# A change to a kernel

A Trainium2 kernel in Tile. Each change is traced through the code before it is run; then its result is given, and at the end why.

## The inputs

From the reference program:

~~~python
D_MODEL = 1024
BATCH = 1
SEQ = 512
DEPTH = 2
GRID_W = 64
CTX_LEN = 256
N_MIXERS = 2
N_MLA_LAYERS = (DEPTH + N_MIXERS - 1) // N_MIXERS
N_POOL_LAYERS = DEPTH // N_MIXERS
MLA_HEADS = 8
QK_NOPE_DIM = 128
QK_ROPE_DIM = 64
V_HEAD_DIM = 128
Q_LORA_RANK = 384
KV_LORA_RANK = 256
MLA_IN_DIM = Q_LORA_RANK + KV_LORA_RANK + QK_ROPE_DIM
ROPE_THETA = 10000.0
Q_BLOCK = 128
POOL_WINDOWS = (2, 4, 8, 16)
N_POOL_GROUPS = 4
POOL_GROUP_DIM = D_MODEL // N_POOL_GROUPS
PEER_HEADS = 8
PEER_N_KEYS = 128
PEER_N_EXPERTS = PEER_N_KEYS * PEER_N_KEYS
PEER_QUERY_DIM = 256
PEER_HALF = PEER_QUERY_DIM // 2
PEER_TOPK = 16
PEER_BLOCK = 128
LN_EPS = 1e-5
RMS_EPS = 1e-6
DEEPNORM_ALPHA = (2.0 * DEPTH) ** 0.25
DEEPNORM_BETA = (8.0 * DEPTH) ** -0.25
N_MOD = 6
kernel_name = "hybrid_mla_pool_peer_prefix_dit"
_drawn_inputs = setup_inputs
def setup_inputs(seed: int = 0) -> dict:
    key = jax.random.key(seed)
    ks = jax.random.split(key, 24)
    nrm = lambda k, shp, s: jax.random.normal(k, shp, jnp.float32) * s
    D = D_MODEL
    return {
        "x": nrm(ks[0], (BATCH, SEQ, D), 1.0),
        "c": nrm(ks[1], (BATCH, D), 1.0),
        "ctx": nrm(ks[2], (BATCH, CTX_LEN, D), 1.0),
        "c_ctx": nrm(ks[3], (D,), 1.0),
        "w_mod": nrm(ks[4], (DEPTH, D, N_MOD * D), 0.5 * D ** -0.5),
        "b_mod": nrm(ks[5], (DEPTH, N_MOD * D), 0.02),
        "ln_g": 1.0 + nrm(ks[6], (DEPTH, 2, D), 0.05),
        "ln_b": nrm(ks[7], (DEPTH, 2, D), 0.02),
        "mla_w_in": nrm(ks[8], (N_MLA_LAYERS, D, MLA_IN_DIM), D ** -0.5),
        "mla_q_norm": 1.0 + nrm(ks[9], (N_MLA_LAYERS, Q_LORA_RANK), 0.05),
        "mla_kv_norm": 1.0 + nrm(ks[10], (N_MLA_LAYERS, KV_LORA_RANK), 0.05),
        "mla_w_uq": nrm(ks[11], (N_MLA_LAYERS, Q_LORA_RANK, MLA_HEADS * (QK_NOPE_DIM + QK_ROPE_DIM)), Q_LORA_RANK ** -0.5),
        "mla_w_ukv": nrm(ks[12], (N_MLA_LAYERS, KV_LORA_RANK, MLA_HEADS * (QK_NOPE_DIM + V_HEAD_DIM)), KV_LORA_RANK ** -0.5),
        "mla_w_o": nrm(ks[13], (N_MLA_LAYERS, MLA_HEADS * V_HEAD_DIM, D), DEEPNORM_BETA * (MLA_HEADS * V_HEAD_DIM) ** -0.5),
        "pool_w_in": nrm(ks[14], (N_POOL_LAYERS, D, D), D ** -0.5),
        "pool_w_grp": nrm(ks[15], (N_POOL_LAYERS, N_POOL_GROUPS, POOL_GROUP_DIM, POOL_GROUP_DIM), POOL_GROUP_DIM ** -0.5),
        "pool_scale": 1.0 + nrm(ks[16], (N_POOL_LAYERS, D), 0.1),
        "pool_w_out": nrm(ks[17], (N_POOL_LAYERS, D, D), DEEPNORM_BETA * D ** -0.5),
        "peer_w_q": nrm(ks[18], (DEPTH, D, PEER_HEADS * PEER_QUERY_DIM), D ** -0.5),
        "peer_k1": nrm(ks[19], (DEPTH, PEER_HEADS, PEER_N_KEYS, PEER_HALF), PEER_HALF ** -0.5),
        "peer_k2": nrm(ks[20], (DEPTH, PEER_HEADS, PEER_N_KEYS, PEER_HALF), PEER_HALF ** -0.5),
        "peer_u": nrm(ks[21], (DEPTH, PEER_N_EXPERTS, D), D ** -0.5),
        "peer_v": nrm(ks[22], (DEPTH, PEER_N_EXPERTS, D), DEEPNORM_BETA),
    }
def setup_inputs(seed=0):
    import zlib
    import numpy as np
    out = dict(_drawn_inputs(seed))
    spreads = {}
    factors = {'ctx': 8.0,
     'c_ctx': 4.011,
     'b_mod': 3.244,
     'mla_q_norm': 8.0,
     'mla_kv_norm': 8.0,
     'mla_w_uq': 4.507,
     'pool_scale': 5.064}
    for name, (base, spread) in spreads.items():
        noise = np.random.default_rng([zlib.crc32(name.encode()), seed]).standard_normal(out[name].shape)
        drawn = base * np.exp(spread * noise) if base else spread * noise
        out[name] = __import__('jax').numpy.asarray(drawn.astype(out[name].dtype))
    for name, factor in factors.items():
        out[name] = (out[name] * factor).astype(out[name].dtype)
    return out
~~~

## The kernel

This version passes the check below. Parts that the changes do not touch are left out, as marked.

~~~python
import math
from contextlib import ExitStack
import numpy as np
import concourse.bass as bass
import concourse.tile as tile
from concourse import mybir
from concourse._compat import with_exitstack
from concourse.masks import make_identity
F32 = mybir.dt.float32
BF = mybir.dt.bfloat16
F16 = mybir.dt.float16
I32 = mybir.dt.int32
# ... lines 13 to 15 left out
OP = mybir.AluOpType
AX = mybir.AxisListType
PS = bass.MemoryType.PSUM
D = 1024
S = 512
C = 256
L = S + C
NT = S // 128
H = 8
DC = D // 128
QR, KR, RD = 384, 256, 64
# ... lines 27 to 32 left out
ND = 3
TD = ND * 128
GT = 16
GS = 32768.0
CUT = (0, 36, 82, 128)
# ... lines 38 to 43 left out
def body(ctx: ExitStack, tc, A):
    nc = tc.nc
    ctx.enter_context(tc.manual_schedule())
    const = ctx.enter_context(tc.tile_pool(name="const", bufs=1))
    small = ctx.enter_context(tc.tile_pool(name="small", bufs=4))
# ... lines 49 to 52 left out
    eps = const.tile([128, 3], F32, name="eps")
# ... lines 54 to 58 left out
    mcol = [const.tile([128, 6, DC], F32, name=f"mcol{l}") for l in range(2)]
# ... lines 60 to 63 left out
    class Pool:
        def __init__(self, name, side=None, **kw):
            self.cm = tc.tile_pool(name=name, bufs=1, **({"side": side} if side else {}), **kw)
            self.p = self.cm.__enter__()
        def tile(self, *a, **kw):
            return self.p.tile(*a, **kw)
        def close(self):
            self.cm.__exit__(None, None, None)
    def mm(out, lhsT, rhs, first, last):
        nc.tensor.matmul(out, lhsT, rhs, start=first, stop=last)
    def mm3(out, a, b, first, last):
        nc.tensor.matmul(out, a[0], b[0], start=first, stop=False)
        nc.tensor.matmul(out, a[0], b[1], start=False, stop=False)
        nc.tensor.matmul(out, a[1], b[0], start=False, stop=last)
# ... lines 78 to 90 left out
    def fold(i, l, s, ml, v):
        nc.vector.tensor_tensor(coef[:, i, 0, :], lncol[:, l, s, 0, :], mcol[ml][:, v + 1, :], op=OP.mult)
        nc.vector.tensor_tensor(coef[:, i, 1, :], lncol[:, l, s, 1, :], mcol[ml][:, v + 1, :], op=OP.mult)
        nc.vector.tensor_tensor(coef[:, i, 1, :], coef[:, i, 1, :], mcol[ml][:, v, :], op=OP.add)
# ... lines 95 to 98 left out
    def norm_end(wk, x, r):
        nc.vector.scalar_tensor_tensor(r, x, ALPHA, r, op0=OP.mult, op1=OP.add)
        st = small.tile([128, 2, 6], F32, name="st")
        for k in range(2):
            nc.vector.bn_stats(st[:, k, :], r[:, k * 512:(k + 1) * 512])
        mv = small.tile([128, 4], F32, name="mv")
# ... lines 105 to 108 left out
        nc.scalar.activation(r, r, AF.Identity, scale=mv[:, 2:3], bias=mv[:, 3:4])
# ... lines 110 to 115 left out
    def to_hT(psum, dst, xn, i):
        for half in range(2):
# ... lines 118 to 121 left out
            for k in range(4):
                c = half * 4 + k
                src = p[:, k * 128:(k + 1) * 128]
                if half:
                    nc.vector.tensor_scalar(dst[:, c, :], src, coef[:, i, 0, c:c + 1], coef[:, i, 1, c:c + 1],
                                            op0=OP.mult, op1=OP.add)
                else:
                    nc.scalar.activation(dst[:, c, :], src, AF.Identity, scale=coef[:, i, 0, c:c + 1],
                                         bias=coef[:, i, 1, c:c + 1])
    WQ = 3
    class Route:
        def __init__(self, l, side):
            self.l, self.side = l, side
            self.keep = Pool("keep", side=side)
            self.ids = self.keep.tile([128, 2, NT, H, TK], F32, name="ids")
            self.T = self.keep.tile([128, NT, H, TK], F32, name="T")
            self.pool = Pool("route", side=side)
            self.hT = self.pool.tile([128, DC, S], F32, name="h2T")
            self.kT = self.pool.tile([128, 2 * H, 128], F32, name="kT")
            self.wq = {}
        def fetch(self):
            for hh in range(WQ):
                self.load(hh)
            nc.sync.dma_start(self.kT, A["peer_k"][self.l])
        def begin(self, p):
            self.q = {}
            for n0, n1 in ((0, TD), (TD, S)):
                for hh in range(2):
# ... lines 150 to 152 left out
                    if n1 == S:
                        self.q_copy(hh, p[:, hh * 512:(hh + 1) * 512])
                yield
        def q_copy(self, hh, p):
            self.q[hh] = self.pool.tile([128, S], F32, name="qT", bufs=2)
            nc.scalar.copy(self.q[hh], p)
            self.load(hh + WQ)
        def load(self, hh):
            if hh < 2 * H:
                self.wq[hh] = self.pool.tile([128, DC, 128], F32, name="wq", bufs=WQ)
                nc.sync.dma_start(self.wq[hh], A["peer_w_q"][self.l, hh])
# ... lines 164 to 172 stand in the diff
            return w
        def dot(w, s, dst, keep=False):
            o = w
            if keep:
                o = m1.tile([128, D], F32, name="mscr")
            nc.vector.scalar_tensor_tensor(o, w, 1.0, s, op0=OP.mult, op1=OP.mult, accum_out=dst)
        qg = m1.tile([128, 3], F32, name="qg")
        kg = m1.tile([128, 2], F32, name="kg")
        rope = m1.tile([128, 2, NT, 32], F32, name="rope")
        m2 = Pool("m2")
        cqT = [m2.tile([128, 3, S], R32, name=f"cqT{k}") for k in range(2)]
        ckvT = [m2.tile([128, 2, L], R32, name=f"ckvT{k}") for k in range(2)]
        krH = m2.tile([128, L], R32, name="krH")
        krS = m2.tile([128, L], R32, name="krS")
        qrH = m2.tile([128, H, S], R32, name="qrH")
# ... lines 188 to 195 stand in the diff
        vwh = [wv.tile([128, 2, D], R32, name=f"vw{k}") for k in range(2)]
        rwh = [wv.tile([128, 3, 512], R32, name=f"rw{k}") for k in range(2)]
        ss = wv.tile([128, 2, L // 128], F32, name="ss")
        mv = wv.tile([128, L // 128, 2], F32, name="zmv")
# ... lines 200 to 209 stand in the diff
                return
            w0, w1 = first if c == 0 else (mod_load(0, 0, c), mod_load(0, 1, c))
            h_ = zp.tile([128, L], F32, name="hz", bufs=3)
            nc.sync.dma_start(h_[:, :S], A["xT"][:, c, :])
            wi = zp.tile([128, 704], F32, name="wi", bufs=4)
            nc.sync.dma_start(wi, A["mla_w_in"][c * 128:(c + 1) * 128, :])
            if c == 0:
                nc.sync.dma_start(sc_x, bcast(A["c_ctx"], D))
            nc.sync.dma_start(h_[:, S:], A["ctxT"][:, c, :])
            ld[c] = (w0, w1, h_, wi)
        nc.sync.dma_start(sc_c, bcast(A["c"], D))
        first = [mod_load(0, v, 0) for v in range(2)]
        nc.sync.dma_start(bm, A["b_mod"])
        nc.scalar.activation(sc_c, sc_c, AF.Silu)
        z_load(0)
        nc.sync.dma_start(qg, A["mla_q_norm"])
        nc.sync.dma_start(kg, A["mla_kv_norm"])
        nc.sync.dma_start(rope, A["rope"])
        z_load(1)
        for c in range(DC):
            w0, w1, h_, wi = ld.pop(c)
            for v, w in ((0, w0), (1, w1)):
                dot(w, sc_c, mcol[0][:, v, c:c + 1], keep=True)
            if c:
                for v, w in ((0, w0), (1, w1)):
                    dot(w, sc_x, mctx[:, v, c:c + 1])
            z_load(c + 2)
            if c == 2:
                nc.sync.dma_start(vw, A["w_v"])
                nc.sync.dma_start(rw, A["w_qr"])
# ... lines 240 to 243 left out
            if c == 0:
                for v in (1, 4):
                    nc.vector.tensor_scalar(bm[:, :, v, :], bm[:, :, v, :], 1.0, None, op0=OP.add)
            nc.vector.tensor_tensor(mcol[0][:, 0:2, c], mcol[0][:, 0:2, c], bm[:, 0, 0:2, c], op=OP.add)
            nc.scalar.activation(h_[:, :S], h_[:, :S], AF.Identity, scale=mcol[0][:, 1, c:c + 1],
                                 bias=mcol[0][:, 0, c:c + 1])
            if c == 0:
                nc.scalar.activation(sc_x, sc_x, AF.Silu)
                for v, w in ((0, w0), (1, w1)):
                    dot(w, sc_x, mctx[:, v, c:c + 1])
            nc.vector.tensor_tensor(mctx[:, :, c], mctx[:, :, c], bm[:, 0, 0:2, c], op=OP.add)
            nc.scalar.activation(h_[:, S:], h_[:, S:], AF.Identity, scale=mctx[:, 1, c:c + 1],
                                 bias=mctx[:, 0, c:c + 1])
            f, e = c == 0, c == DC - 1
            def ctx_part():
                for t in range(2):
                    mm(zC[t][:, :320], h_[:, S + t * 128:S + (t + 1) * 128], wi[:, QR:], f, e)
            if c:
                ctx_part()
            for t in range(NT):
                ht = h_[:, t * 128:(t + 1) * 128]
                mm(zA[t], ht, wi[:, :512], f, e)
                nc.tensor.matmul(zB[t // 2][:, t % 2 * 256:t % 2 * 256 + 192], ht, wi[:, 512:],
# ... lines 267 to 269 left out
        zp.close()
        nc.scalar.activation(eps[:, 2:3], eps[:, 1:2], AF.Sqrt)
        wp = Pool("mw")
        zs, krs = {}, {}
        def rotate(dst, src, t, heads):
            cos = rope[:, 0, t, None, :].to_broadcast([128, heads, 32])
            sin = rope[:, 1, t, None, :].to_broadcast([128, heads, 32])
            s1, s2 = src[:, :, :32], src[:, :, 32:]
            tmp = wp.tile([128, 4, H, 32], F32, name="rtmp", bufs=2)
            t1, t2, t3, t4 = [tmp[:, k, :heads, :] for k in range(4)]
            nc.vector.tensor_tensor(t1, s1, cos, op=OP.mult)
            nc.vector.tensor_tensor(t2, s2, sin, op=OP.mult)
            nc.vector.tensor_tensor(t3, s1, sin, op=OP.mult)
            nc.vector.tensor_tensor(t4, s2, cos, op=OP.mult)
            nc.vector.tensor_tensor(dst[:, :, :32], t1, t2, op=OP.subtract)
# ... lines 285 to 323 stand in the diff
            if gain is None:
                w = slice(col, col + n)
                nc.scalar.copy(krH[:, w], p[:, :n])
                nc.scalar.copy(krS[:64, w], p[:64, :n])
                nc.vector.tensor_tensor(krS[64:, w], p[64:, :n], krH[64:, w].bitcast(F32), op=OP.subtract)
            else:
# ... lines 330 to 345 stand in the diff
                w = m2.tile([128, 5, 128], F32, name="hw", bufs=2)
                nc.sync.dma_start(w, A["w_head"][h])
                hraw[h] = w
        def head_split(h):
            if h < H:
                hw[h] = [m2.tile([128, 5, 128], R32, name=f"hw{k}") for k in range(2)]
                split(hw[h][0], hw[h][1], hraw.pop(h))
                head_load(h + 2)
        def project(h, part, p):
            w = hw[h]
            if part == 0:
                qk[h] = ([m2.tile([128, S], R32, name=f"qn{k}", bufs=2) for k in range(2)],
                         [m2.tile([128, L], R32, name=f"kn{k}", bufs=2) for k in range(2)])
                for k in range(3):
                    mm3(p, [w[0][:, k], w[1][:, k]], [cqT[0][:, k], cqT[1][:, k]], k == 0, k == 2)
                split(qk[h][0][0], qk[h][0][1], p)
            else:
                c = slice(0, 512) if part == 1 else slice(512, L)
                n = c.stop - c.start
                for k in range(2):
                    mm3(p[:, :n], [w[0][:, 3 + k], w[1][:, 3 + k]], [ckvT[0][:, k, c], ckvT[1][:, k, c]],
                        k == 0, k == 1)
                split(qk[h][1][0][:, c], qk[h][1][1][:, c], p[:, :n])
# ... lines 369 to 380 stand in the diff
                dot(w, sc_c, mcol[l][:, v, ch:ch + 1])
# ... lines 382 to 395 stand in the diff
            for k in range(3):
                mm3(p, [x[:, k, t * 128:(t + 1) * 128] for x in cqT], [x[:, k, :] for x in rwh], k == 0, k == 2)
            qr = qrs[t] = wp.tile([128, H, 2, RD], F32, name="qr", bufs=2)
            rotate(qr[:, :, 0, :], p.rearrange("p (h e) -> p h e", h=H), t, H)
            nc.scalar.copy(qr[:, :, 1, :], qr[:, :, 0, :])
        def q_turn(t):
            qr = qrs.pop(t)
            ts = slice(t * 128, (t + 1) * 128)
            for part in range(2):
                p = bank()
                for k in range(4):
                    nc.tensor.transpose(p[:, k * 128:(k + 1) * 128],
                                        qr[:, 4 * part + k].rearrange("p a b -> p (a b)"), ident)
                p = p.rearrange("p (a b) -> p a b", a=4)
                q = qrH[:, 4 * part:4 * part + 4, ts]
                nc.scalar.copy(q, p)
# ... lines 412 to 435 stand in the diff
        mO = Pool("mO", side="right")
        wo = {}
        def wo_load(h):
            if h < H:
                wo[h] = mO.tile([128, D], F32, name="wo", bufs=4)
                nc.sync.dma_start(wo[h], A["mla_w_o"][h * 128:(h + 1) * 128, :])
        O = mO.tile([128, NT, D], F32, name="O")
        at = Pool("att")
        pa = Pool("psT", space=PS)
        steps = [(h, t) for h in range(H) for t in range(NT)]
        Sx, Px, PTx, sums = {}, {}, {}, {}
        def scores(i):
            h, t = steps[i]
            tok = slice(t * 128, (t + 1) * 128)
# ... lines 450 to 452 left out
            for n0, n1 in ((0, 512), (512, L)):
                mm3(p[:, n0:n1], [x[:, tok] for x in q], [x[:, n0:n1] for x in k], True, False)
                mm(p[:, n0:n1], qrH[:, h, tok], krS[:, n0:n1], False, False)
                mm(p[:, n0:n1], qrL[r0:r0 + 64, h // 2, tok], krH[r0:r0 + 64, n0:n1], False, True)
            mx = sums[i] = small.tile([128, 4], F32, name="mx", bufs=6)
            nc.vector.reduce_max(mx[:, 0:1], p[:, :L], axis=AX.X)
            nc.vector.tensor_scalar(mx[:, 1:2], mx[:, 0:1], -scale, None, op0=OP.mult)
            Sx[i] = p
        def soft(i):
            p, mx = Sx.pop(i), sums[i]
            P = Px[i] = at.tile([128, L], F32, name="P", bufs=3)
            nc.scalar.activation(P, p[:, :L], AF.Exp, scale=scale, bias=mx[:, 1:2], accum_out=mx[:, 2:3])
        def turn_p(i):
            P = Px.pop(i)
# ... lines 467 to 470 left out
            nc.scalar.copy(PT.rearrange("p a b -> p (a b)"), pt[:, :L])
        def weigh(i):
            h, t = steps[i]
            PT, mx = PTx.pop(i), sums.pop(i)
# ... lines 475 to 477 left out
            nc.vector.reciprocal(mx[:, 3:4], mx[:, 2:3])
            nc.scalar.activation(O[:, t, h * 128:(h + 1) * 128], po, AF.Copy, scale=mx[:, 3:4])
        def projection(j):
            h, part = divmod(j + 1, 4)
            if part < 3 and h + 1 < H:
                project(h + 1, part, pa.tile([128, 512], F32, name="qk"))
        projection(-1)
# ... lines 485 to 491 stand in the diff
                scores(i + 2)
            projection(i)
            weigh(i)
            if i + 2 < len(steps):
                soft(i + 2)
            if t == 2:
# ... lines 498 to 515 stand in the diff
        m1.close()
        rt = Route(0, "left")
        wk = Pool("mn", side="right")
        pw = Pool("psW", space=PS)
        grow = wk.tile([128, D], F32, name="grow")
# ... lines 521 to 531 stand in the diff
        tr = PT_()
        OT = {}
        def o_turn(t):
            OT[t] = [wk.tile([128, H, 128], R32, name=f"OT{k}", bufs=2) for k in range(2)]
            for half in range(2):
                p = tr.tile([128, 512], F32, name="tr")
                for k in range(4):
# ... lines 539 to 542 left out
        woh = [[wk.tile([128, D], R32, name=f"wo{k}{h}") for k in range(2)] for h in range(H)]
        def y_tile(t):
            y = pw.tile([128, 1024], F32, name="y", bufs=2)
            for h in range(H):
                if t == 0:
                    split(woh[h][0], woh[h][1], wo.pop(h))
                    wo_load(h + 4)
                for half in range(2):
                    w = slice(half * 512, (half + 1) * 512)
                    mm3(y[:, w], [x[:, h, :] for x in OT[t]], [x[:, w] for x in woh[h]], h == 0, h == H - 1)
            return y
        def y_norm(t, y):
            r = norm_begin(wk, y, grow)
            xn[t] = norm_end(wk, xr[t], r)
            affine(wk, xn[t], ln, x_mid[0][:, t, :], (nc.gpsimd, nc.gpsimd))
        o_turn(0)
# ... lines 559 to 575 stand in the diff
        next(start)
# ... lines 577 to 582 stand in the diff
        win = [rows_at(c, 1)[:, 0, :] for c in range(DC)]
        hf = {3: fin.hf}
        z = fin.flat[:, :NT * D].rearrange("p (t d) -> p t d", t=NT)
        band = fin.flat[:, NT * D:NT * D + 4 * 3 * 144].rearrange("p (g v n) -> p g v n", g=4, v=3)
        nc.sync.dma_start(band, A["band"])
        fin.rest()
        pw = Pool("psP", space=PS)
        class TR:
            def tile(self, shape, dt, name):
                return pw.tile(shape, dt, name="tr", bufs=2)
        tr = TR()
        zp = Pool("pmZ", side="right")
        wh, hq = {}, {}
# ... lines 596 to 599 left out
        def z_tile(t, hook):
            if t == 3:
                ps = [pu.tile([128, 512], F32, name=n) for n in ("pA", "pG")]
            else:
                p = pw.tile([128, 1024], F32, name="y", bufs=2)
                ps = [p[:, :512], p[:, 512:]]
            h_ = hf.pop(t)
            hh = hq.pop(t, None)
            for c in range(DC):
# ... lines 609 to 611 left out
                if k >= 0 and k not in wh:
                    wh[k] = halves(win[k], f"w{k}", 1)
                for half in range(2):
                    w = slice(half * 512, (half + 1) * 512)
                    if t == 3:
                        mm(ps[half], h_[:, c, :], win[c][:, w], c == 0, c == DC - 1)
                    else:
                        mm3(ps[half], [x[:, c * 128:(c + 1) * 128] for x in hh], [x[:, w] for x in wh[c]],
                            c == 0, c == DC - 1)
            for half in range(2):
                nc.scalar.copy(z[:, t, half * 512:(half + 1) * 512], ps[half])
        order = (3, 0, 1, 2)
        for i, t in enumerate(order):
            if i + 1 < NT:
                xn = fin.tile(order[i + 1])
            def hook():
                if i + 1 < NT:
                    h_ = hf[order[i + 1]] = rows_at(8 + (i + 1) % 2, 1)[:, 0, :].rearrange("p (c n) -> p c n", c=DC)
# ... lines 630 to 665 left out
        wk = Pool("pn", side="left")
        grow = wk.tile([128, D], F32, name="grow")
        ln = wk.tile([128, 2, D], F32, name="ln")
        load_ln(ln, 1, 0)
        xr = {}
        def x_load(t):
            if t < NT:
                xr[t] = wk.tile([128, D], F32, name="xr", bufs=2)
                nc.sync.dma_start(xr[t], x_out[:, t, :])
# ... lines 675 to 729 left out
    def peer(rt):
# ... lines 731 to 751 left out
        NB = 128
        PRE = NS - CUT[1]
        LEAD = 3
        GEND = 120
        seq = [("U", b, k) for b in range(PRE + 2) for k in range(2)]
# ... lines 757 to 761 left out
        pos_of = {k: i for i, k in enumerate(seq)}
        raw, HL = {}, {}
        st = {"fetch": 0, "prep": 0}
# ... lines 765 to 772 left out
        def prep(n):
            while st["prep"] < min(n, len(seq)):
                i = st["prep"]
                r = raw.pop(i)
                h_ = d1.tile([128, 512], R32, name="hi", bufs=5)
                l_ = d1.tile([128, 512], R32, name="lo", bufs=5)
                split(h_, l_, r)
                HL[i] = (h_, l_)
                st["prep"] += 1
        gel, WHL, Wt = {}, {}, {}
# ... lines 783 to 800 left out
        V, I, Ib, later = {}, {}, {}, []
# ... lines 802 to 919 left out
        nc.vector.reciprocal(sm, sm)
        nc.vector.tensor_tensor(gate, gate, sm[:, :, :, None].to_broadcast([128, NT, H, TK]), op=OP.mult)
        later.pop(0)()
        u_next(2)
        def route(t):
# ... lines 925 to 927 left out
            if t < ND:
                ts = slice(t * 128, (t + 1) * 128)
# ... lines 930 to 932 left out
                nc.scalar.copy(I1T[:, ts], p[:, 128:256])
                nc.scalar.activation(gT[:, 0, ts], p[:, 0:128], AF.Copy, scale=GS)
                nc.vector.scalar_tensor_tensor(gT[:, 1, ts], p[:, 0:128], GS, gT[:, 0, ts], op0=OP.mult,
                                               op1=OP.subtract)
                nc.scalar.copy(I2T[:, ts], p[:, 256:384])
            else:
                nc.gpsimd.tensor_scalar(r, i2, 128.0, float(l * NEXP), op0=OP.mult, op1=OP.add)
                nc.gpsimd.tensor_tensor(r, r, i1, op=OP.add)
# ... lines 941 to 944 left out
        qp.close()
        rt.pool.close()
        rt.keep.close()
        psA.close()
        d2 = Pool("dense2", side=Y)
        psAcc = Pool("psAcc", space=PS)
        acc = [psAcc.tile([128, 2, 512], F32, name=f"acc{t}") for t in range(ND)]
        def w_mul(b):
            Wt[b] = d2.tile([128, TD], F32, name="W", bufs=2)
            nc.vector.tensor_tensor(Wt[b], gel.pop(b), ring[:, b % NS, :], op=OP.mult)
        def w_hi(b):
            wh = d2.tile([128, TD], R32, name="WH", bufs=3)
            nc.scalar.copy(wh, Wt[b])
            WHL[b] = [wh]
        def w_lo(b):
            wl = d2.tile([128, TD], R32, name="WL", bufs=3)
# ... lines 961 to 974 stand in the diff
                prep(i + 4)
                h_, l_ = HL.pop(i)
                for t in range(ND):
                    ts = slice(t * 128, (t + 1) * 128)
                    mm3(acc[t][:, k, :], (wh[:, ts], wl[:, ts]), (h_, l_), b == 0, False)
                if k == 0 and hook:
                    hook()
        NG = TD // GT
        oh = {}
        def g_oh(c, g):
            ts, n = slice(g * GT, (g + 1) * GT), CUT[c + 1] - CUT[c]
            o1 = d2.tile([128, 128, GT], F16, name="oh1", bufs=2)
            nc.vector.tensor_tensor(o1, I1T[:, None, ts].to_broadcast([128, 128, GT]), rep, op=OP.is_equal)
            eq = d2.tile([128, CMAX, GT], F16, name="eq2", bufs=1)[:, :n]
            nc.vector.tensor_tensor(eq, I2T[:, None, ts].to_broadcast([128, n, GT]), rep[:, CUT[c]:CUT[c + 1], :],
                                    op=OP.is_equal)
            o2 = d2.tile([128, 2, CMAX, GT], F16, name="oh2", bufs=2)[:, :, :n]
            nc.vector.tensor_tensor(o2, eq[:, None].to_broadcast([128, 2, n, GT]),
                                    gT[:, :, None, ts].to_broadcast([128, 2, n, GT]), op=OP.mult)
            oh[c, g] = (o1, o2)
        def g_mm(c, g, half):
            lo, hi = CUT[c], CUT[c + 1]
            o1, o2 = oh[c, g] if half == 0 else oh.pop((c, g))
            if c == 0:
                j = 2 * g + half
                p = acc[j % ND][:, j // ND % 2, :]
# ... lines 1001 to 1006 left out
            ts = slice(g * GT + half * GT // 2, g * GT + (half + 1) * GT // 2)
            wrap = (lo // NS + 1) * NS
            for a, b in ((lo, min(hi, wrap)), (wrap, hi)):
                if a < b:
                    nc.scalar.activation(ring[:, a % NS:a % NS + b - a, ts],
                                         p[:, :, a - lo:b - lo].rearrange("p t i -> p i t"), AF.Copy, scale=1 / GS)
# ... lines 1013 to 1035 left out
        for _ in pipe:
# ... lines 1037 to 1050 left out
        def g_step():
# ... lines 1052 to 1054 left out
            if i < NSEL:
                nc.vector.scalar_tensor_tensor(r, r, 1.0, h2g, op0=OP.mult, op1=OP.mult,
                                               accum_out=aa[:, i:i + 1])
                if i == NSEL - 1:
                    nc.scalar.activation(wa, aa, AF.Gelu)
                    nc.vector.tensor_tensor(wa, wa, ga, op=OP.mult)
                    accg.append(pp.tile([128, D], F32, name="accg", tag="ga"))
            elif i == NSEL:
                nc.vector.tensor_scalar(accg[0], r, wa[:, 0:1], None, op0=OP.mult)
            else:
                k = i - NSEL
                nc.vector.scalar_tensor_tensor(accg[0], r, wa[:, k:k + 1], accg[0], op0=OP.mult, op1=OP.add)
            step["i"] += 1
        def rows_at(i, n):
            return flat[:, 16 * TD + i * D:16 * TD + (i + n) * D].rearrange("p (a b) -> p a b", a=n)
        class Fin:
            def __init__(self):
                self.dG, self.psU, self.flat, self.rows_at = dG, psU, flat, rows_at
                self.wk = Pool("fin", side=X)
                self.grow = rows_at(12, 1)[:, 0, :]
                self.ln = rows_at(10, 2)
                self.n = 0
                load_ln(self.ln, l, 1)
# ... lines 1078 to 1080 left out
                row_form(self, self.grow, mcol[l][:, 5, :])
            def tile(self, *a, **kw):
                if len(a) > 1:
                    return psU.tile([128, 512], F32, name="pG")
                return self.norm(*a)
            def load(self, t):
                self.x[t] = rows_at(13 + self.n % 2 if l == 0 else self.n, 1)[:, 0, :]
                self.n += 1
                nc.sync.dma_start(self.x[t], x_mid[l][:, t, :])
            def norm(self, t):
                xn = norm_end(self.wk, self.x.pop(t), self.r.pop(t))
                if l == 0:
# ... lines 1093 to 1095 left out
                    affine(self.wk, xn, self.ln, x_out[:, t, :], (nc.gpsimd, nc.gpsimd))
                else:
                    affine(self.wk, xn, self.ln, A["out"][t * 128:(t + 1) * 128, :], (nc.gpsimd, nc.gpsimd))
                return xn
            def finish(self):
                v = {}
                def begin(t):
                    r = self.r[t] = self.wk.tile([128, D], F32, name="nr", bufs=3)
                    v[t] = small.tile([128, 6], F32, name="fv")
                    nc.vector.tensor_tensor(r, acc[t].rearrange("p a b -> p (a b)"), self.grow, op=OP.mult)
                    nc.vector.scalar_tensor_tensor(r, self.x.pop(t), ALPHA, r, op0=OP.mult, op1=OP.add,
                                                   accum_out=v[t][:, 0:1])
                    nc.vector.tensor_scalar(v[t][:, 1:2], v[t][:, 0:1], -1.0 / D, None, op0=OP.mult)
# ... lines 1109 to 1124 stand in the diff
                    nc.vector.reciprocal(v[t][:, 4:5], v[t][:, 3:4])
                    for half in range(2):
                        w = slice(half * 512, (half + 1) * 512)
# ... lines 1128 to 1140 stand in the diff
                self.xn = self.norm(3)
            def turn(self):
                if l == 0:
                    self.hf = rows_at(8, 1)[:, 0, :].rearrange("p (c n) -> p c n", c=DC)
                    to_hT(self, self.hf, self.xn, 1)
            def rest(self):
                for t in range(ND):
                    self.r[t] = norm_begin(self.wk, acc[t].rearrange("p a b -> p (a b)"), self.grow)
                psAcc.close()
            def close(self):
                self.wk.close()
# ... lines 1152 to 1158 left out
        count = [0] * NB
# ... lines 1160 to 1164 left out
        for b in range(NB):
            if b in burst:
                c0, b0, done = CUT[burst[b]] - 2, b, 0
            todo = 0
            if count[b]:
                todo = 2 * NG * (b + 1 - b0) // (c0 - b0) - done
                done += todo
# ... lines 1172 to 1177 left out
            if b + 2 < NB:
                w_hi(b + 2)
            if PRE + 2 <= u < NB:
                u_block(u, hook)
            if b + 2 < NB:
# ... lines 1183 to 1185 left out
            while left[0]:
# ... lines 1187 to 1215 left out
def _constants():
    n_freq = RD // 4
    row = np.repeat(np.arange(S // 64), 64).astype(np.float32)
    col = np.tile(np.arange(64), S // 64).astype(np.float32)
# ... lines 1220 to 1235 left out
def kernel(**inputs):
# ... lines 1237 to 1275 left out
    A = {n: nc.dram_tensor(f"in_{n}_dram", a.shape, mybir.dt.from_np(a.dtype), kind="ExternalInput").ap()
         for n, a in arrays.items()}
    A["peer_v"] = A["peer_v_rows"].rearrange("(l b p) d -> l b p d", l=2, b=128)
    A["out"] = nc.dram_tensor("out_0_dram", (S, D), F32, kind="ExternalOutput").ap()
# ... lines 1280 to 1283 left out
~~~

## The check

Each version is built for the chip and then run in the instruction-level simulator with its race detector on. The run must end, and the outputs must be finite and agree with the reference within bounds. A version can fail by a data race, a semaphore race, a deadlock, NaN or inf, wrong values, a read of memory that it has not written, or a refusal by the build. The simulator fills memory that was never written with NaN and refuses most reads of bytes that still belong to an earlier tile. Tile gives a tile its slot at its first write; tiles of one tag take their slots in the order in which the code first writes them, while other ready work may be reordered; a deadlock over slots is found when the kernel is built.

## Change 1, to the kernel above

~~~diff
--- before.py
+++ after.py
@@ -164,9 +164,10 @@
     def mla():
         scale = DK ** -0.5
         m1 = Pool("m1")
-        sc_c = m1.tile([128, D], F32, name="sc_c")
+        ml = Pool("ml", side="right")
+        sc_c = ml.tile([128, D], F32, name="sc_c")
         sc_x = m1.tile([128, D], F32, name="sc_x")
-        bm = m1.tile([128, 2, 6, DC], F32, name="bm")
+        bm = ml.tile([128, 2, 6, DC], F32, name="bm")
         def mod_load(l, v, ch):
             w = m1.tile([128, D], F32, name="wmod", bufs=4)
             nc.sync.dma_start(w, A["w_mod"][l, v, ch])
@@ -188,8 +189,8 @@
         qrL = m2.tile([128, 4, S], R32, name="qrL")
         vt = m2.tile([128, L // 128, D], F32, name="vt")
         ps = Pool("psZ", space=PS)
-        def bank():
-            return ps.tile([128, 512], F32, name="b", bufs=8)
+        def bank(side=False):
+            return ps.tile([128, 512], F32, name="c" if side else "b", bufs=2 if side else 6)
         wv = Pool("mv")
         vw = vt[:, 4:6, :]
         rw = vt[:, 2:4, :].rearrange("p a b -> p (a b)")[:, :3 * 512].rearrange("p (a b) -> p a b", a=3)
@@ -200,10 +201,12 @@
         zst = [wv.tile([128, 2, 6], F32, name=f"zst{k}") for k in range(2)]
         junk = wv.tile([128, QR], F32, name="junq")
         nc.vector.memset(ss[:, 0, :], 1.0)
+        zside = [wv.tile([128, 640], F32, name=f"zn{k}") for k in range(2)]
+        kside = [wv.tile([128, 2, RD], F32, name=f"kr{k}") for k in range(2)]
         zp = Pool("z")
         zA = [bank() for _ in range(NT)]
         zB = [bank() for _ in range(NT // 2)]
-        zC = [bank() for _ in range(2)]
+        zC = [bank(True) for _ in range(2)]
         ld = {}
         def z_load(c):
             if c >= DC:
@@ -285,39 +288,8 @@
             nc.vector.tensor_tensor(dst[:, :, 32:], t3, t4, op=OP.add)
         parts = {}
         order = (4, 5, 0, 1, 2, 3)
-        for t in order:
-            if t < NT:
-                b = zB[t // 2][:, t % 2 * 256:t % 2 * 256 + 192]
-                parts[t] = [zA[t][:, QR:512], b[:, :128], b[:, 128:]]
-            else:
-                b = zC[t - NT]
-                parts[t] = [b[:, :128], b[:, 128:256], b[:, 256:320]]
-            st = zst[t % 2]
-            for k in range(2):
-                nc.vector.bn_stats(st[:, k, :], parts[t][k])
-            nc.vector.bn_aggr(mv[:, t, :], st)
-            if t < NT:
-                nc.scalar.activation(junk, zA[t][:, :QR], AF.Square, scale=QR ** -0.5, accum_out=ss[:, 0, t:t + 1])
-        nc.vector.tensor_tensor(ss[:, 1, :], mv[:, :, 0], mv[:, :, 0], op=OP.mult)
-        nc.vector.tensor_tensor(ss[:, 1, :], ss[:, 1, :], mv[:, :, 1], op=OP.add)
-        nc.scalar.activation(ss[:, 0:2, :], ss[:, 0:2, :], AF.Sqrt, bias=eps[:, 1:2])
-        nc.vector.reciprocal(ss[:, 0:2, :], ss[:, 0:2, :])
-        for t in order:
-            z = zs[t] = wp.tile([128, 640], F32, name="zn", bufs=6)
-            for k in range(2):
-                nc.vector.tensor_scalar(z[:, QR + k * 128:QR + (k + 1) * 128], parts[t][k], ss[:, 1, t:t + 1], None,
-                                        op0=OP.mult)
-            if t < NT:
-                nc.scalar.activation(z[:, :QR], zA[t][:, :QR], AF.Copy, scale=ss[:, 0, t:t + 1])
-        for t in order:
-            kr = krs[t] = wp.tile([128, 2, RD], F32, name="kr", bufs=6)
-            if t < NT:
-                rotate(kr[:, 0:1, :], parts[t][2][:, None, :], t, 1)
-            else:
-                nc.scalar.copy(kr[:, 0, :], parts[t][2])
-            nc.scalar.copy(kr[:, 1, :], kr[:, 0, :])
         def turn(dst, col, tiles, src, gain):
-            p = bank()
+            p = bank(tiles[0] >= NT)
             n = len(tiles) * 128
             for i, t in enumerate(tiles):
                 nc.tensor.transpose(p[:, i * 128:(i + 1) * 128], src(t), ident)
@@ -330,16 +302,6 @@
                 nc.scalar.activation(dst[0][:, col:col + n], p[:, :n], AF.Copy, scale=gain)
                 nc.vector.scalar_tensor_tensor(dst[1][:, col:col + n], p[:, :n], gain,
                                                dst[0][:, col:col + n].bitcast(F32), op0=OP.mult, op1=OP.subtract)
-        both = (((4, 5), S), ((0, 1, 2, 3), 0))
-        for tiles, col in both:
-            for k in range(2):
-                turn([ckvT[0][:, k], ckvT[1][:, k]], col, tiles,
-                     lambda t: zs[t][:, QR + k * 128:QR + (k + 1) * 128], kg[:, k:k + 1])
-        for k in range(3):
-            turn([cqT[0][:, k], cqT[1][:, k]], 0, (0, 1, 2, 3), lambda t: zs[t][:, k * 128:(k + 1) * 128],
-                 qg[:, k:k + 1])
-        for tiles, col in both:
-            turn(None, col, tiles, lambda t: krs[t].rearrange("p a b -> p (a b)"), None)
         hraw, hw, qk = {}, {}, {}
         def head_load(h):
             if h < H:
@@ -369,12 +331,26 @@
         head_load(0)
         head_load(1)
         units = [(0, v, ch) for v in (2, 3, 4, 5) for ch in range(DC)] + \
-                [(1, v, ch) for v in range(6) for ch in range(DC)]
+                [(1, v, ch) for v in range(4) for ch in range(DC)]
         queue = []
         def unit_load():
             if units:
                 u = units.pop(0)
                 queue.append((u, mod_load(*u)))
+        late = [(v, ch) for v in (4, 5) for ch in range(DC)]
+        lateq = []
+        def late_load():
+            if late:
+                v, ch = late.pop(0)
+                w = mO.tile([128, D], F32, name="wo", bufs=4)
+                nc.sync.dma_start(w, A["w_mod"][1, v, ch])
+                lateq.append((v, ch, w))
+        def late_unit(n):
+            for _ in range(n):
+                if lateq:
+                    v, ch, w = lateq.pop(0)
+                    dot(w, sc_c, mcol[1][:, v, ch:ch + 1])
+                    late_load()
         def unit():
             if queue:
                 (l, v, ch), w = queue.pop(0)
@@ -382,14 +358,63 @@
                 unit_load()
         for _ in range(3):
             unit_load()
-        def v_tile(t):
+        def v_tile(t, n=1, side=False):
             for half in range(2):
-                p = bank()
+                p = bank(side)
                 for k in range(2):
                     a = [x[:, k, t * 128:(t + 1) * 128] for x in ckvT]
                     mm3(p, a, [x[:, k, half * 512:(half + 1) * 512] for x in vwh], k == 0, k == 1)
                 nc.scalar.copy(vt[:, t, half * 512:(half + 1) * 512], p)
-                unit()
+                for _ in range(n):
+                    unit()
+        for tiles in ((4, 5), (0, 1, 2, 3)):
+            for t in tiles:
+                if t < NT:
+                    b = zB[t // 2][:, t % 2 * 256:t % 2 * 256 + 192]
+                    parts[t] = [zA[t][:, QR:512], b[:, :128], b[:, 128:]]
+                else:
+                    b = zC[t - NT]
+                    parts[t] = [b[:, :128], b[:, 128:256], b[:, 256:320]]
+                st = zst[t % 2]
+                for k in range(2):
+                    nc.vector.bn_stats(st[:, k, :], parts[t][k])
+                nc.vector.bn_aggr(mv[:, t, :], st)
+                if t < NT:
+                    nc.scalar.activation(junk, zA[t][:, :QR], AF.Square, scale=QR ** -0.5,
+                                         accum_out=ss[:, 0, t:t + 1])
+            if tiles[0] == 0:
+                v_tile(4, 0, True)
+            w = slice(tiles[0], tiles[-1] + 1)
+            nc.vector.tensor_tensor(ss[:, 1, w], mv[:, w, 0], mv[:, w, 0], op=OP.mult)
+            nc.vector.tensor_tensor(ss[:, 1, w], ss[:, 1, w], mv[:, w, 1], op=OP.add)
+            nc.scalar.activation(ss[:, 0:2, w], ss[:, 0:2, w], AF.Sqrt, bias=eps[:, 1:2])
+            nc.vector.reciprocal(ss[:, 0:2, w], ss[:, 0:2, w])
+            for t in tiles:
+                z = zs[t] = wp.tile([128, 640], F32, name="zn", bufs=4) if t < NT else zside[t - NT]
+                for k in range(2):
+                    nc.vector.tensor_scalar(z[:, QR + k * 128:QR + (k + 1) * 128], parts[t][k], ss[:, 1, t:t + 1],
+                                            None, op0=OP.mult)
+                if t < NT:
+                    nc.scalar.activation(z[:, :QR], zA[t][:, :QR], AF.Copy, scale=ss[:, 0, t:t + 1])
+            if tiles[0] == 0:
+                v_tile(5, 0, True)
+            for t in tiles:
+                kr = krs[t] = wp.tile([128, 2, RD], F32, name="kr", bufs=4) if t < NT else kside[t - NT]
+                if t < NT:
+                    rotate(kr[:, 0:1, :], parts[t][2][:, None, :], t, 1)
+                else:
+                    nc.scalar.copy(kr[:, 0, :], parts[t][2])
+                nc.scalar.copy(kr[:, 1, :], kr[:, 0, :])
+            col = S if tiles[0] >= NT else 0
+            for k in range(2):
+                turn([ckvT[0][:, k], ckvT[1][:, k]], col, tiles,
+                     lambda t: zs[t][:, QR + k * 128:QR + (k + 1) * 128], kg[:, k:k + 1])
+        both = (((4, 5), S), ((0, 1, 2, 3), 0))
+        for k in range(3):
+            turn([cqT[0][:, k], cqT[1][:, k]], 0, (0, 1, 2, 3), lambda t: zs[t][:, k * 128:(k + 1) * 128],
+                 qg[:, k:k + 1])
+        for tiles, col in both:
+            turn(None, col, tiles, lambda t: krs[t].rearrange("p a b -> p (a b)"), None)
         qrs = {}
         def q_rope(t):
             p = bank()
@@ -412,24 +437,29 @@
                 for r, w in ((0, slice(0, 64)), (1, slice(64, 128))):
                     nc.vector.tensor_tensor(qrL[w, 2 * part:2 * part + 2, ts], p[w, r::2, :],
                                             q[w, r::2, :].bitcast(F32), op=OP.subtract)
+        def units_(n):
+            for _ in range(n):
+                unit()
         q_rope(0)
-        v_tile(0)
+        head_split(0)
+        v_tile(0, 0)
         q_rope(1)
         q_turn(0)
-        v_tile(1)
+        units_(2)
+        v_tile(1, 0)
         q_rope(2)
         q_turn(1)
-        v_tile(2)
+        units_(2)
+        v_tile(2, 0)
         q_rope(3)
         q_turn(2)
-        head_split(0)
-        v_tile(3)
+        units_(2)
+        v_tile(3, 0)
         q_turn(3)
+        units_(0)
         for part in range(3):
             project(0, part, bank())
         head_split(1)
-        v_tile(4)
-        v_tile(5)
         wp.close()
         wv.close()
         ps.close()
@@ -485,7 +515,7 @@
         for i in range(2):
             scores(i)
             soft(i)
-        done = 12
+        done = 6
         for i, (h, t) in enumerate(steps):
             turn_p(i)
             if i + 2 < len(steps):
@@ -498,18 +528,17 @@
                 head_split(h + 2)
             if 6 <= i < 10:
                 wo_load(i - 6)
-            want = 12 + min(68, (i + 1) * 68 // 30)
+            want = 6 + min(58, (i + 1) * 58 // 30)
             while done < want:
                 unit()
                 done += 1
         while queue:
             unit()
         for l in range(2):
-            v = slice(2, 6) if l == 0 else slice(0, 6)
+            v = slice(2, 6) if l == 0 else slice(0, 4)
             nc.vector.tensor_tensor(mcol[l][:, v, :], mcol[l][:, v, :], bm[:, l, v, :], op=OP.add)
         fold(0, 0, 0, 0, 3)
         fold(1, 0, 1, 1, 0)
-        fold(2, 1, 0, 1, 3)
         pa.close()
         at.close()
         m2.close()
@@ -521,11 +550,12 @@
         ln = wk.tile([128, 2, D], F32, name="ln")
         load_ln(ln, 0, 0)
         xr = {}
-        for t in range(NT):
-            xr[t] = wk.tile([128, D], F32, name="xr", bufs=3)
-            nc.sync.dma_start(xr[t], A["x"][t * 128:(t + 1) * 128, :])
-            if t == 2:
-                break
+        def x_load(t):
+            if t < NT:
+                xr[t] = wk.tile([128, D], F32, name="xr", bufs=2)
+                nc.sync.dma_start(xr[t], A["x"][t * 128:(t + 1) * 128, :])
+        x_load(0)
+        x_load(1)
         class PT_:
             def tile(self, shape, dt, name):
                 return pw.tile(shape, dt, name="tr", bufs=4)
@@ -559,17 +589,23 @@
         for t in range(NT):
             if t + 1 < NT:
                 o_turn(t + 1)
+            if t:
+                late_unit(1)
             if t == 0:
                 row_form(tr, grow, mcol[0][:, 2, :])
             y = y_tile(t)
             if t == 0:
                 rt.fetch()
-            if t == 1:
-                xr[3] = wk.tile([128, D], F32, name="xr", bufs=3)
-                nc.sync.dma_start(xr[3], A["x"][3 * 128:, :])
+                for _ in range(4):
+                    late_load()
             if t:
                 to_hT(tr, rt.hT[:, :, (t - 1) * 128:t * 128], xn[t - 1], 0)
+                late_unit(5)
             y_norm(t, y)
+            x_load(t + 2)
+        v = slice(4, 6)
+        nc.vector.tensor_tensor(mcol[1][:, v, :], mcol[1][:, v, :], bm[:, 1, v, :], op=OP.add)
+        fold(2, 1, 0, 1, 3)
         start = rt.begin(pw.tile([128, 1024], F32, name="y", bufs=2))
         next(start)
         to_hT(tr, rt.hT[:, :, 3 * 128:], xn[3], 0)
@@ -577,6 +613,7 @@
         pw.close()
         wk.close()
         mO.close()
+        ml.close()
         return rt
     def pool_mixer(fin):
         dG, pu, rows_at = fin.dG, fin.psU, fin.rows_at
@@ -961,14 +998,18 @@
             nc.vector.tensor_tensor(wl, Wt.pop(b), WHL[b][0].bitcast(F32), op=OP.subtract)
             WHL[b].append(wl)
         def v_block(b, hook=None):
-            wh, wl = WHL.pop(b)
+            if b == NB - 2:
+                return
             if b == NB - 1:
-                v = [HL.pop(pos_of["V", b, k]) for k in range(2)]
+                prep(len(seq))
+                w = [(c, WHL.pop(c), [HL.pop(pos_of["V", c, k]) for k in range(2)]) for c in (b - 1, b)]
                 for t in range(ND):
                     ts = slice(t * 128, (t + 1) * 128)
                     for k in range(2):
-                        mm3(acc[t][:, k, :], (wh[:, ts], wl[:, ts]), v[k], False, True)
+                        for c, (wh, wl), v in w:
+                            mm3(acc[t][:, k, :], (wh[:, ts], wl[:, ts]), v[k], False, c == b)
                 return
+            wh, wl = WHL.pop(b)
             for k in range(2):
                 i = pos_of["V", b, k]
                 fetch(i + 6)
@@ -1109,16 +1150,15 @@
                     nc.scalar.activation(rows_at(4, 1)[:, 0, :], r, AF.Square, bias=v[t][:, 1:2],
                                          accum_out=v[t][:, 2:3])
                     nc.scalar.activation(v[t][:, 3:4], v[t][:, 2:3], AF.Sqrt, scale=1.0 / D, bias=eps[:, 0:1])
-                def rstd(t):
+                def end(t):
+                    r, o = self.r[t], rows_at(5 + t, 1)[:, 0, :]
                     nc.vector.reciprocal(v[t][:, 4:5], v[t][:, 3:4])
                     nc.vector.scalar_tensor_tensor(v[t][:, 5:6], v[t][:, 1:2], 1.0, v[t][:, 4:5], op0=OP.mult,
                                                    op1=OP.mult)
-                    nc.scalar.activation(self.r[t], self.r[t], AF.Identity, scale=v[t][:, 4:5], bias=v[t][:, 5:6])
-                def end(t):
-                    o = rows_at(5 + t, 1)[:, 0, :]
-                    nc.vector.tensor_tensor(o, self.r[t], self.ln[:, 0, :], op=OP.mult)
+                    nc.scalar.activation(r, r, AF.Identity, scale=v[t][:, 4:5], bias=v[t][:, 5:6])
+                    nc.gpsimd.tensor_tensor(o, r, self.ln[:, 0, :], op=OP.mult)
                     nc.gpsimd.tensor_tensor(o, o, self.ln[:, 1, :], op=OP.add)
-                    nc.sync.dma_start(A["out"][t * 128:(t + 1) * 128, :], o)
+                    nc.gpsimd.dma_start(A["out"][t * 128:(t + 1) * 128, :], o)
                 def plain(t):
                     r, o = self.r[t], rows_at(5 + t, 1)[:, 0, :]
                     nc.vector.scalar_tensor_tensor(o, r, v[t][:, 1:2], self.ln[:, 0, :], op0=OP.add, op1=OP.mult)
@@ -1128,13 +1168,14 @@
                         nc.vector.scalar_tensor_tensor(o[:, w], o[:, w], v[t][:, 4:5], self.ln[:, 1, w], op0=OP.mult,
                                                        op1=OP.add)
                         nc.sync.dma_start(A["out"][t * 128:(t + 1) * 128, w], o[:, w])
+                root = small.tile([128, 1], F32, name="root")
+                nc.scalar.activation(root, eps[:, 0:1], AF.Sqrt)
                 begin(0)
                 begin(1)
-                rstd(0)
+                end(0)
                 begin(2)
-                end(0)
-                plain(1)
-                plain(2)
+                for t in (1, 2):
+                    plain(t)
                 psAcc.close()
             def last(self):
                 self.r[3] = norm_begin(self.wk, accg[0], self.grow)
~~~

### Trace

1. Hunks in order.
   - `sc_c` and `bm` move from `m1` to a new right-side pool `ml`.
   - `bank` splits PSUM into tag "b" (6) and tag "c" (2).
   - `zside` and `kside` join `wv`; `zC` takes tag "c".
   - The norm and turn code moves below `v_tile` and runs as (4,5), then (0,1,2,3).
   - `units` shrinks by 16. Those become `late` loads through `mO` tag "wo".
   - `v_tile` for 4 and 5 moves up, `head_split(0)` moves up, and the unit counts change.
   - `fold(2,...)` moves to after the y loop, `xr` goes to 2 slots, and `ml.close()` is added.
   - `v_block` merges blocks 126 and 127.
   - `finish` moves tile 0's first multiply and its output DMA to GpSimd and adds `root`.

2. PSUM. Tags give 6 + 2 = 8 banks, which is all that the Trainium skill gives per partition. The "b" tiles are zA0..3, zB0..1; "c" holds zC0..1. Does a turn take a slot before its old readers are written? For (4,5), zC's last readers are `nc.scalar.copy(kr[:, 0, :], parts[t][2])`, which stand before `turn(...)`. The "c" sequence is zC0, zC1, two ckv turns, four v halves, one kr turn, each evacuated before the slot's next turn. For (0..3), the first `bank()` comes after the z scaling and `rotate`, so zA0 is free. No slot waits on a later instruction.

3. Statistics by part. First trip: w = 4:6. `ss[:, 0, w]` is the memset 1.0, `ss[:, 1, w]` comes from `mv[:, 4:6]`, just written. Second trip: w = 0:4; `ss[:, 0, 0:4]` gets the four `accum_out` values before Sqrt. Does the first Sqrt spoil columns 0:4? Its slice excludes them. All six columns are processed exactly once.

4. Context tiles. `zside[0]` is written in columns 384:640 only; the turn reads `QR + k*128`, 384:640. The q turns use tiles 0..3 only, with 0:384 written by the Copy. `kside` has row 0 copied, then row 1. "zn" and "kr" with 4 slots serve t = 0..3 once each. Unwritten bytes of `zside` have no reader.

5. Early `v_tile(4, 0, True)`. It reads ckvT columns 512:640, written on the first trip with `col` = 512. It writes `vt[:, 4]`, where raw `vw = vt[:, 4:6, :]` lived. Are the halves `vwh` taken by then? The split lies in left-out lines; the earlier program used `vwh` in `v_tile(0)`, and no printed line from the z loop to there fills it, so it sits in or before the z loop (240 to 243), before both forms. The second part reads columns 640:768, also written. `v_tile(2)` overwrites `rw` as before, after `rwh`. Tile's access history orders these WARs.

6. Heads. `head_load(0)` and `(1)` fill both "hw" slots. `head_split(0)` consumes the first before `head_load(2)`. hw0 and hw1 have one slot; `head_split(1)` still follows the three `project(0, ...)`. That order holds.

7. Unit count. `units` is 32 + 32 = 64. Three loads are queued; `units_(2)` thrice does 6, `units_(0)` none. In attention `want` ends at 6 + 58 = 64. With `wmod` at 4 slots and 3 queued, each `dot` precedes the next load. `mcol[1][:, 0:4]` is complete before its add and `fold(1, 0, 1, 1, 0)`, which reads entries 0 and 1.

8. Late units. `mO` is bound before any call. "wo" slots: wo[0..7] are all loaded by h = 3 of `y_tile(0)` and all split by h = 7; then four `late_load` calls follow. t = 1 does 1 + 5, t = 2 reaches 12, t = 3 would reach 18 but stops at 16. The final load is at item 12. Is `sc_c` still alive after `m1.close()`? It is in `ml`, closed after `mO`. The dot writes its own w, with `keep` false, so it needs nothing of `m1`. Then the add over 4:6 and `fold(2, 1, 0, 1, 3)`, reading entries 3 and 4, follow all 16. The +1 on `bm` entry 4 covers both layers. Only coef 0 is read in this loop.

9. `xr`. Loads 0 and 1, then `x_load(t + 2)` after `y_norm(t)`. xr[2] takes xr[0]'s slot after its reader, xr[3] takes xr[1]'s; t + 2 = 4, 5 do nothing.

10. Pool stacks and space. Right: ml, mO, mn; closes run mn, mO, ml. Left: at, m2, m1, then Route. In the wp phase, wv grows 5120 + 1024 = 6144 bytes and wp shrinks 6144; the 4096 + 384 bytes merely change side. The z phase grows 6144, but its zp (20480 visible) plus the new wv stays under the later wp phase (28672 plus the same wv). In mn, ml adds 4480 and xr frees 4096: net 384 bytes. The fuller sum needs `norm_begin` and `affine`, which are left out. `root` adds one tiny tag. A refusal for space stays possible but small.

11. `v_block`. At b = 126 it returns. At b = 125, k = 1, `prep(i + 4)` has prepared through V127's first half; before the last pop HL holds 4. At b = 127 `prep(len(seq))` makes the fourth remaining pair; 4 live of 5 slots. This takes the V entries as the tail of `seq`, whose full definition is left out; `fetch(i + 6)` at 125 then covers them. WH and WL at 3 slots: 125, 126, 127 live at most, and no later `w_hi` because `b + 2 < NB` fails. Could the skipped hook at 126 lose work? The bursts' `c0` values are `CUT - 2`, so they end before it, and `while left[0]` drains what remains; the bodies are not printed.

12. Accumulation. In the last block each acc[t][:, k] receives c = 126 with last False, then c = 127 with last True. No start flag appears, so earlier sums persist, as the Trainium skill's PSUM page says of a matmul without the first flag. The (k, c) pairs each occur once.

13. `finish`. `rstd`'s three operations now open `end(0)`, after `begin(0)` produced v[0][:, 3]. Is GpSimd legal here? r, ln and o are SBUF, so the PSUM ban does not apply. The second GpSimd add reads o on the same partitions as the first wrote; by the Trainium skill's GPSIMD page each core owns its 16 partitions, and Tile tracks the pair and the DMA read. rows_at(5) is apart from rows 4, 6, 7 and 10..12. The output DMA casts nothing. `root` reads an initialized `eps` and is not consumed in the printed lines.

14. Weighing. No printed line yields a stale read, a slot cycle or a lost term. The riskiest new access is `v_tile(4, 0, True)` over raw `vw`, closed by the halves existing before the z loop's end. Residual doubt lies in space for mn and the hidden hook and `seq` lines. The forecast is a pass.

Verdict before the run: it passes the check (chance of passing: 82 in 100).

### Result

The version passed the check.

## Why change 1 passed

A near version read memory that it had not written, or went out of bounds:

~~~text
RuntimeError: Attempt to read data for sbuf tensor mcol1_79 (id: 10) accessed memory that's partially uninitialized
~~~

From that version to this one (the hunks that bear on the fault; 3 others are left out):

~~~diff
--- before.py
+++ after.py
@@ -331,5 +332,5 @@
         head_load(1)
         units = [(0, v, ch) for v in (2, 3, 4, 5) for ch in range(DC)] + \
-                [(1, v, ch) for v in range(6) for ch in range(DC)]
+                [(1, v, ch) for v in range(4) for ch in range(DC)]
         queue = []
         def unit_load():
@@ -337,4 +338,18 @@
                 u = units.pop(0)
                 queue.append((u, mod_load(*u)))
+        late = [(v, ch) for v in (4, 5) for ch in range(DC)]
+        lateq = []
+        def late_load():
+            if late:
+                v, ch = late.pop(0)
+                w = mO.tile([128, D], F32, name="wo", bufs=4)
+                nc.sync.dma_start(w, A["w_mod"][1, v, ch])
+                lateq.append((v, ch, w))
+        def late_unit(n):
+            for _ in range(n):
+                if lateq:
+                    v, ch, w = lateq.pop(0)
+                    dot(w, sc_c, mcol[1][:, v, ch:ch + 1])
+                    late_load()
         def unit():
             if queue:
@@ -514,16 +529,15 @@
             if 6 <= i < 10:
                 wo_load(i - 6)
-            want = 6 + min(44, (i + 1) * 44 // 30)
+            want = 6 + min(58, (i + 1) * 58 // 30)
             while done < want:
                 unit()
                 done += 1
-        while False:
+        while queue:
             unit()
         for l in range(2):
-            v = slice(2, 6) if l == 0 else slice(0, 6)
+            v = slice(2, 6) if l == 0 else slice(0, 4)
             nc.vector.tensor_tensor(mcol[l][:, v, :], mcol[l][:, v, :], bm[:, l, v, :], op=OP.add)
         fold(0, 0, 0, 0, 3)
         fold(1, 0, 1, 1, 0)
-        fold(2, 1, 0, 1, 3)
         pa.close()
         at.close()
@@ -575,4 +590,6 @@
             if t + 1 < NT:
                 o_turn(t + 1)
+            if t:
+                late_unit(1)
             if t == 0:
                 row_form(tr, grow, mcol[0][:, 2, :])
@@ -580,10 +597,14 @@
             if t == 0:
                 rt.fetch()
-            if t == 1:
-                xr[3] = wk.tile([128, D], F32, name="xr", bufs=3)
-                nc.sync.dma_start(xr[3], A["x"][3 * 128:, :])
+                for _ in range(4):
+                    late_load()
             if t:
                 to_hT(tr, rt.hT[:, :, (t - 1) * 128:t * 128], xn[t - 1], 0)
+                late_unit(5)
             y_norm(t, y)
+            x_load(t + 2)
+        v = slice(4, 6)
+        nc.vector.tensor_tensor(mcol[1][:, v, :], mcol[1][:, v, :], bm[:, 1, v, :], op=OP.add)
+        fold(2, 1, 0, 1, 3)
         start = rt.begin(pw.tile([128, 1024], F32, name="y", bufs=2))
         next(start)
~~~

The place most easily broken is the modulation columns of `mcol[1]`. Each column is written by one `dot(..., mcol[l][:, v, ch:ch + 1])`, and the later `nc.vector.tensor_tensor(mcol[l][:, v, :], ...)` reads whole entries. Every column it reads must already have had its unit.

The near version queued 32 + 48 = 80 units. Its attention loop ran only up to `want = 6 + min(44, ...)`, which is 50 with the six earlier units, and its drain was `while False:`. So 30 units never ran. All 32 of layer 0 ran but only 18 of layer 1, that is `v` 0, 1 and two chunks of 2. The add over `slice(0, 6)` then read unwritten columns, which fits the message naming `mcol1_79`, "partially uninitialized".

This version queues 64, runs 6 + 58 = 64, drains with `while queue:`, and adds only `slice(0, 4)`. The other 16 run through `late_unit`: 1 + 5 in each of `t` = 1, 2, 3 offers 18. They end before the add over `slice(4, 6)` and `fold(2, 1, 0, 1, 3)`. `sc_c` and `bm` outlive `m1.close()` because they sit in `ml`.

The rule, that a read needs an earlier write, comes from the check and the message.

The trace in hindsight. Steps 7 and 8 decided it: 64 units run before the first add, and 16 late ones before the second.

Step 8's "The final load is at item 12" holds: four loads are made up front, then one per item.

Step 2 holds: the `kr` turn for tiles 4 and 5 is the last tile of tag "c" in code order, as its list says, and no slot waits on a later instruction.

Steps 5, 10 and 11 rested on left-out lines: the `vwh` split, the full space sum, and `seq` with the hidden hook. Step 12's start flag for `acc` is printed, as `b == 0` in `v_block`. The pass settles these for the simulator and build; a chip run is not run.

To carry over. When per-column work is split between an early queue and a late one, count the units run before each whole-slice read against the columns it covers, and check the drain condition and the lifetime of the operands of the late units.
